# A change to a kernel

A Trainium2 kernel in raw Bass. Each change is traced through the code before it is run; then its result is given, and at the end why.

## The inputs

From the reference program:

~~~python
D_MODEL = 1024
BATCH = 1
SEQ = 512
DEPTH = 2
N_MIXERS = 2
N_DIFF_LAYERS = (DEPTH + 1) // 2
N_SWA_LAYERS = DEPTH // 2
DIFF_HEADS = 8
DIFF_HEAD_DIM = D_MODEL // DIFF_HEADS // 2
DIFF_Q_BLOCK = 128
SWA_Q_HEADS = 16
SWA_KV_HEADS = 4
SWA_GROUP = SWA_Q_HEADS // SWA_KV_HEADS
SWA_HEAD_DIM = D_MODEL // SWA_Q_HEADS
WINDOW = 128
SWA_BLOCK = WINDOW
ROPE_DIM = 64
ROPE_THETA = 10000.0
D_FF = 2816
CONV_WIDTH = 3
PLE_DIM = 256
EPS = 1e-6
DEPTH_2 = 1
CONV_CH = D_MODEL // 2
CONV_WIDTH_2 = 31
N_HEADS = 8
HEAD_DIM = 64
ATTN_WIDTH = N_HEADS * HEAD_DIM
D_FF_2 = ((8 * D_MODEL // 3 + 255) // 256) * 256
Q_BLOCK = 128
COL_SIZES = (2 * CONV_CH,
             ATTN_WIDTH,
             ATTN_WIDTH,
             ATTN_WIDTH,
             N_HEADS,
             D_MODEL,
             D_MODEL)
IN_COLS = sum(COL_SIZES)
COL_SPLITS = tuple(int(s) for s in np.cumsum(COL_SIZES)[:-1])
_drawn_inputs = setup_inputs
def setup_inputs(seed=0):
    out = dict(first_inputs(seed))
    for name, value in second_inputs(seed + 1).items():
        if name != "x":
            out[name + "_2"] = value
    return out
def setup_inputs(seed=0):
    import zlib
    import numpy as np
    out = dict(_drawn_inputs(seed))
    spreads = {}
    factors = {'ple_norm': 5.292,
     'swa_sinks': 8.0,
     'ffn_conv_b': 3.106,
     'g_mix_2': 5.589,
     'b_dw_2': 4.161,
     'g_conv_ln_2': 22.287,
     'b_conv_ln_2': 23.206,
     'g_q_2': 8.0,
     'g_k_2': 8.0,
     'g_ffn_2': 10.949}
    for name, (base, spread) in spreads.items():
        noise = np.random.default_rng([zlib.crc32(name.encode()), seed]).standard_normal(out[name].shape)
        drawn = base * np.exp(spread * noise) if base else spread * noise
        out[name] = __import__('jax').numpy.asarray(drawn.astype(out[name].dtype))
    for name, factor in factors.items():
        out[name] = (out[name] * factor).astype(out[name].dtype)
    return out
~~~

## The kernel

This version passes the check below. Parts that the changes do not touch are left out, as marked.

~~~python
from contextlib import ExitStack
import numpy as np
import concourse.bass as bass
from concourse import mybir
ALU = mybir.AluOpType
ACT = mybir.ActivationFunctionType
F32 = mybir.dt.float32
F32R = mybir.dt.float32r
I32 = mybir.dt.int32
AX = mybir.AxisListType.X
P = 128
T = 512
# ... lines 13 to 29 left out
STAGES = [("qk1a", 2, 2), ("v1", 8, 8), ("qk1", 14, 14), ("o1", 8, 8)]
for _l in range(3):
    if _l == 1:
        STAGES += [("kq2a", 2, 2), ("v2", 2, 4), ("kq2", 8, 8), ("o2", 8, 8)]
    if _l == 2:
        STAGES += [("a3", 8, 8), ("qk3a", 2, 2), ("v3", 4, 4), ("qk3", 6, 6), ("gb3", 8, 8), ("ao3", 4, 8),
# ... lines 36 to 40 left out
STAGE_BANKS = {"qk1a": (4, 5), "v1": (0, 1, 2, 3, 6, 2, 3, 0), "qk1": (1, 0),
               "kq2a": (4, 5), "v2": (2, 3, 6, 0), "kq2": (1, 0, 0, 0, 0, 0, 0, 0),
               "a3": (0, 1, 2, 3, 4, 5), "qk3a": (0, 1), "v3": (2, 3, 4, 5),
# ... lines 44 to 46 left out
for _name, _ns, _nt in STAGES:
# ... lines 48 to 50 left out
    _banks = STAGE_BANKS.get(_name, (0, 1, 2, 3))
# ... lines 52 to 120 left out
def tile_of(stage, i, j):
    banks = STAGE_BANKS.get(stage, (0, 1, 2, 3))
# ... lines 123 to 125 left out
def build(nc, xT, pT, posd, wts, par, con, lamd, outT):
    ctx = ExitStack()
    with ctx:
# ... lines 129 to 147 left out
        AR = sb("AR", [P, 9344])
# ... lines 149 to 175 left out
        def ar(off, n=1):
            v = AR[:, off:off + n * T]
            return v.rearrange("p (n t) -> p n t", n=n)
# ... lines 179 to 193 left out
        ident = f32(identR)
        one = ccon("ones")
        ones = one.broadcast_to((P, P))
        rC, rS = ar(0)[:, 0, :], ar(512)[:, 0, :]
        swap, qraw = ar(1024, 2), ar(2048, 2)
        prob = ar(3072, 4)
        OA = ar(5120, 8)
        us, cv, av = ar(0, 4), ar(2048, 4), ar(4096, 2)
        PT = ar(8192, 2)
        gt, gu, pp = ar(0, 2), ar(1024, 2), ar(4096, 8)
        atmp, prob3, qraw3, OA3 = ar(0, 6), ar(0, 4), ar(2048, 2), ar(3072, 4)
        G, t3, t6 = ar(0, 8), ar(4096, 2), ar(4096, 6)
        apad = AR[:, 5120:5120 + CT * PADW].rearrange("p (c t) -> p c t", c=CT)
        cvo = ar(7296, 4)
        frow = AR[0:8, 3072:3072 + 3 * T].rearrange("p (n t) -> p n t", n=3)
        angs = ar(0, 6)
        raw_ready = [sem(f"raw_ready{n}") for n in range(RAWS)]
        hi_ready = sem("hi_ready")
        lo_ready = sem("lo_ready")
        slab_done = sem("slab_done")
        tile_free = [sem(f"tile_free{n}") for n in range(BANKS)]
        par_in, con_in, pos_in, lam_in, p_in = (
            sem("par_in"), sem("con_in"), sem("pos_in"), sem("lam_in"), sem("p_in"))
        x_in = [sem(f"x_in{n}") for n in range(4)]
        consts_ready, swapped_ready = sem("consts_ready"), sem("swapped_ready")
        trig_ready = sem("trig_ready")
        sq_ready, sq_used = sem("sq_ready"), sem("sq_used")
        xhi_ready, x_split = sem("xhi_ready"), sem("x_split")
        ss_done, root_ready, r_ready = sem("ss_done"), sem("root_ready"), sem("r_ready")
        rcol_ready, rspread = sem("rcol_ready"), sem("rspread")
        vhi_ready, pad_ready = sem("vhi_ready"), sem("pad_ready")
# ... lines 225 to 254 left out
        dve_step, act_step = sem("dve_step"), sem("act_step")
        out_stored = sem("out_stored")
        block = ctx.enter_context(nc.Block())
        NORMS = ["attn0", "ffn0", "ple0", "attn1", "ffn1", "ple1", "final", "mix", "ffn2"]
        SPLITS = [n for n in NORMS if n != "mix"]
        GAIN = {"attn0": ("attn_norm", 0), "attn1": ("attn_norm", 8), "ffn0": ("ffn_norm", 0),
                "ffn1": ("ffn_norm", 8), "ple0": ("ple_norm", 0), "ple1": ("ple_norm", 8),
                "final": ("both", 0), "ffn2": ("g_ffn", 0)}
        BUF = {"attn0": 0, "ffn0": 1, "ple0": 1, "attn1": 0, "ffn1": 1, "ple1": 1, "final": 0, "ffn2": 0}
# ... lines 264 to 267 left out
        def padded(stage, B, src, t):
            nh = 4 if stage == "v2" else 8
# ... lines 270 to 294 left out
        AHEAD = {1: 1, 2: 2, 3: 1}
# ... lines 296 to 306 left out
        def finished(kind, g):
            if g < 0:
                return BEGUN[kind].get(g)
# ... lines 310 to 361 left out
        def _(pe):
# ... lines 363 to 392 left out
            def spread_norm(norm):
                pe.wait_ge(rcol_ready, NORMS.index(norm) + 1)
                src = {"mix": mixc[:, 0:TB], "final": mixc[:, TB:2 * TB]}.get(norm, rcol)
# ... lines 396 to 437 left out
            def values(stage, norm, slabs, width, parts, half=0, tell=True, halfway=None):
                hi, lo, _ = split_of(norm)
                kk = KC // slabs
                for q in parts:
                    s, slot, _ = slab_of(stage, 0, half * slabs + q)
                    weights(s)
                    for t in range(TB):
                        if q == 0:
                            open_tile(stage, 0, half * TB + t)
                        out = PS[:, tile_of(stage, 0, half * TB + t)[0], 0:width]
                        for k in range(q * kk, q * kk + kk):
                            c = (k - q * kk) * width
                            tk = slice(t * P, t * P + P)
                            w, v = whi[:, slot, c:c + width], wlo[:, slot, c:c + width]
                            last = mm3(out, hi[:, k, tk], lo[:, k, tk], w, v, k == 0, k == KC - 1)
                        if halfway and t == TB // 2 - 1:
                            halfway()
                    if tell:
                        last.then_inc(slab_done, 1)
# ... lines 457 to 480 left out
                        last = mm3(PS[:, tile_of(stage, 0, t)[0], :], whi[:, slot, c],
                                   wlo[:, slot, c], hi[:, k, :], lo[:, k, :], k == 0, k == KC - 1)
                        if k == KC - 1:
                            last.then_inc(slab_done, 1 + (t == 1 and meanwhile is not None))
            def all_values(kind):
                stage = f"v{kind}"
                for t in range(4, 8) if kind == 1 else range(4):
                    bank, before = tile_of(stage, 0, t)
                    pe.wait_ge(tile_free[bank], before + 2)
            def scores(kind, g):
                j, qb = g // 4, g % 4
                b = j % 2
# ... lines 493 to 500 stand in the diff
                    if kind == 3 and j == 0:
                        pe.wait_ge(cc_ready, 1)
                outs = []
                for s in range(2):
                    n = SC0[kind] + 2 * g + s
                    back = {1: 2, 2: 4, 3: 3}[kind]
                    if n >= back:
                        pe.wait_ge(exp_ready, n - back + 1)
                    if kind == 2 and g == 1 and s == 1:
                        bank, before = tile_of("kq2", 0, 0)
                        pe.wait_ge(tile_free[bank], before + 2)
                    rows, cols = slice(64 * s, 64 * s + 64), slice(qb * P, qb * P + P)
# ... lines 513 to 582 left out
                          h in (0, OFIRST), False)
                if h in (OFIRST - 1, 7):
                    pe.wait_ge(epsq_ready, 1 if h < OFIRST else 2)
                    rows = epsq[:, :].rearrange("p (h q) -> p h q", q=4)
                    for q in range(4):
                        last = mm(PS[0:8, 6, q * P:q * P + P], rows[:, :, q], ident, False, q == 3)
                last.then_inc(osum_done, 1)
            def spread_factor(h):
                pe.wait_ge(orinv_ready, 1 if h < OFIRST else 2)
                if h >= 2:
                    pe.wait_ge(onorm_ready, h - 1)
                row = CCOLS["ident"][0] + h
                mm(PS[:, spread_bank(h), :], con_sb[0:8, row:row + 1].broadcast_to((8, P)),
# ... lines 596 to 612 stand in the diff
                        scores(kind, g + AHEAD[kind])
                    if kind == 3 and g and finished(kind, g - 2) is not None:
                        head_spread(finished(kind, g - 2))
                    if piece(kind, g):
                        t, part, parts = piece(kind, g)
                        project_qk(PROJ[kind], norm, t - 2 if kind == 3 else t, part, parts)
                    if kind == 1:
                        if g % 4 == 1 and g > 4:
                            output_squares(g // 4 - 1)
                        for h in SPREAD.get(g, ()):
                            spread_factor(h)
                    transposes(kind, g)
                    if g and g % GROUP == 0:
# ... lines 626 to 659 left out
                    for m in range(4):
                        out = open_tile(stage, 0, 4 * q + m)
                        for k in range(2):
                            c = (2 * m + k) * P
                            last = mm3(out, whi[:, slot, c:c + P], wlo[:, slot, c:c + P],
                                       qkhi[:, 0, k, :], qklo[:, 0, k, :], k == 0, k == 1)
                    last.then_inc(slab_done, 1)
                hi, lo, ready = split_of(f"ple{l}")
                tiles(f"gate{l}", KC, hi, lo, KC, ready, f"ple{l}")
            first_pair("qk1a", "attn0")
            pe.wait_ge(consts_ready, 3)
            values("v1", "attn0", 4, T, (0,))
# ... lines 672 to 677 stand in the diff
            tiles("o1", KC, chunks(Bhi[0]), chunks(Blo[0]), KC, (o_split, 0), lead=3,
                  late=8 - OFIRST, meanwhile=lambda: [spread_factor(h) for h in range(OFIRST, 8)])
            feed_forward(0)
            embedding(0)
            first_pair("kq2a", "attn1", lambda: values("v2", "attn1", 2, 256, (0,), tell=False))
            norm_sum("attn1")
            values("v2", "attn1", 2, 256, (1,), halfway=lambda: spread_norm("attn1"))
            project_qk("kq2", "attn1", 0)
            attention(2, "attn1", ((1, 0, 1),))
            tiles("o2", KC, chunks(Bhi[0]), chunks(Blo[0]), KC, (o_split, 8))
            feed_forward(1)
            embedding(1)
            hi, lo, ready = split_of("final")
            tiles("a3", 4, hi, lo, KC, ready, lead=3)
# ... lines 692 to 694 left out
            tile("a3", 0, 4, hi, lo, KC, halfway=mix_sums)
            tile("a3", 0, 5, hi, lo, KC, halfway=lambda: spread_norm("mix"))
# ... lines 697 to 704 left out
            for t in range(6, 8):
                tile("a3", 0, t, hi, lo, KC)
            for t in range(2):
                project_qk("qk3a", "final", t)
            values("v3", "final", 4, T, (0,))
            head_sums(0)
            head_sums(1)
            values("v3", "final", 4, T, (1,))
            head_spread(0)
            head_spread(1)
            values("v3", "final", 4, T, (2, 3))
# ... lines 716 to 764 left out
        def _(act):
# ... lines 766 to 770 left out
            def used(stage, i, j, more=True):
                s, slot, half = slab_of(stage, i, j)
                act.wait_ge(slab_done, s + 1)
                if more:
                    high(s + RING, slot, half + RING // RAWS)
# ... lines 776 to 788 left out
            def root(norm):
                n = NORMS.index(norm)
                act.wait_ge(ss_done, n + 1)
                act.activation(rootc[:, :], PS[:, 7, 0:TB], ACT.Sqrt, scale=1.0 / D, bias=eps[:, 0:1])\
                   .then_inc(root_ready, 1)
# ... lines 794 to 798 left out
                    body(1)
                else:
                    with act.Fori(0, n) as i:
                        body(i)
            def residual(stage, norm, last=False):
                if norm:
                    act.wait_ge(r_ready, NORMS.index(norm))
                def body(i):
                    for j in range(4):
                        used(stage, i, j, not (last and i == 1))
                        if norm:
                            freed(stage, i, j)
# ... lines 811 to 819 stand in the diff
                            act.wait_ge(pad_ready, {"v2": 4, "v3": 8}[stage])
                    for t in range(TB):
                        bank, _ = tile_of(stage, 0, hf * TB + t)
                        if stage == "v1":
                            outs = [(Bhi[1][:, :].rearrange("p (k n) -> p k n", k=TB)
                                     [:, t, hf * T:hf * T + T], PS[:, bank, :])]
                        else:
                            outs = padded(stage, Bhi, PS[:, bank, 0:width], t)
                        for out, src in outs:
# ... lines 829 to 839 stand in the diff
                bank, _ = tile_of(stage, 0, t)
                if n >= 2:
                    act.wait_ge(rope_ready, n - 1)
                for to, of in ((0, 32), (32, 0), (64, 96), (96, 64)):
                    last = act.activation(swap[to:to + 32, n % 2, :], PS[of:of + 32, bank, :], ACT.Copy)
                last.then_inc(swap_ready, 1)
            def q_high(n, b, which):
                act.wait_ge(rope_ready, n + 1)
                act.activation(qkhi[:, b, which, :], qraw[:, n % 2, :], ACT.Copy,
                               scale=(QSCALE, 1.0)[which]).then_inc(qhi_ready, 1)
            def exps(kind, g):
                for s in range(2):
                    n = SC0[kind] + 2 * g + s
                    nb = band(kind, g % 4)[1]
                    act.wait_ge(max_ready, n + 1)
                    if g >= 2:
                        act.wait_ge(trans_done, PB0[kind] + HP[kind] * (g - 2)
                                    + (s + 1 if HP[kind] == 2 else 1))
                    total = sum1[:, g:g + 1] if kind == 1 and s == 0 else rsum[:, n % 4:n % 4 + 1]
                    act.activation(probs(kind)[:, 2 * (g % 2) + s, 0:nb * P],
                                   PS[:, score_bank(kind, n), 0:nb * P], ACT.Exp,
                                   bias=nmax[:, n % 4:n % 4 + 1], accum_out=total)\
                       .then_inc(exp_ready, 1)
                if kind == 2:
                    c = (SC0[2] + 2 * g) % 4
                    act.wait_ge(sdiff_ready, g + 1)
                    act.activation(rsum[:, 4 + c:6 + c], sdiff[:, c:c + 2], ACT.Exp)\
                       .then_inc(sink_ready, 1)
# ... lines 868 to 886 left out
            def output_root(last):
                act.wait_ge(osum_done, 8 if last else OFIRST)
                if last:
                    act.wait_ge(orinv_ready, 1)
                act.activation(acc[0:8, :], PS[0:8, 6, :], ACT.Sqrt, scale=1.0 / P)\
                   .then_inc(oroot_ready, 1)
            def normed_high(h):
                act.wait_ge(onorm_ready, h + 1)
                act.activation(chunks(Bhi[0])[:, h, :], OA[:, h, :], ACT.Copy, scale=gs[:, 0:1])\
                   .then_inc(ohi_ready, 1)
            def attention(kind):
                steps = 4 * PAIRS[kind]
# ... lines 899 to 905 stand in the diff
                        exps(kind, g + 1)
                    if kind == 3 and begun is not None:
                        head_square(begun)
                    if kind == 3 and halfway is not None:
                        head_high(halfway)
                    prob_high(kind, g)
                    if kind < 3 and begun is not None:
                        q_high(*place_of(kind, begun))
                    if kind == 2:
                        for c in OSPLIT.get(g, ()):
                            output_high(OA, c)
                    if g % 4 == 0 and g:
# ... lines 918 to 920 left out
                    if kind == 1:
                        for h in SPREAD.get(g, ()):
# ... lines 923 to 928 left out
                    if done is not None and kind < 3:
                        swap_halves(PROJ[kind], done, place_of(kind, done)[0])
                    if done is not None and kind == 3:
                        used(*qk3(done))
# ... lines 933 to 937 left out
            def feed_forward(l, last=False):
                root(f"ffn{l}")
                n0 = l * FC
                for p, n in enumerate(PARTS):
                    stage = f"up{l}.{p}"
                    def body(i):
                        for pair in range(2):
                            q = PART0[p] + 2 * i + pair
                            for u in range(2):
                                used(stage, i, 2 * pair + u)
# ... lines 948 to 969 left out
            def embedding(l, nxt):
                for q in range(2):
                    used(f"pp{l}", 0, q)
# ... lines 973 to 976 left out
                root(f"ple{l}")
                act.wait_ge(r_ready, NORMS.index(nxt))
                def body(i):
                    for j in range(4):
                        m = 4 * i + j
                        if m < 2:
                            used(f"gate{l}", i, j)
# ... lines 984 to 986 left out
                        act.wait_ge(ple_added, KC * l + m + 1)
                        square_and_high(nxt, m, j % 2)
                        if m >= 2:
                            used(f"gate{l}", i, j)
                rounds(2, body)
            def split_p(l):
                act.wait_ge(p_in, 16 * l + 16)
                for k in range(2):
                    act.activation(qkhi[:, 0, k, :], PT[:, k, :], ACT.Copy).then_inc(phi_ready, 1)
            def fetch_p(l):
                act.dma_start(PT, pT[l]).then_inc(p_in, 16)
            act.dma_start(par_sb[:, :], par).then_inc(par_in, 16)
            for q in range(4):
                act.dma_start(X[:, 2 * q:2 * q + 2, :], xT[:, 2 * q:2 * q + 2, :]).then_inc(x_in[q], 16)
            act.dma_start(con_sb[:, :], con).then_inc(con_in, 16)
            act.dma_start(AR[:, 0:T].bitcast(I32), posd).then_inc(pos_in, 16)
            act.dma_start(AR[:, 4096:4096 + 256], lamd).then_inc(lam_in, 16)
            act.wait_ge(par_in, 16)
            for m in range(KC):
                if m % 2 == 0:
# ... lines 1007 to 1020 stand in the diff
            output_square(7)
            output_root(True)
            for h in (6, 7):
                normed_high(h)
            residual("o1", "ffn0")
            fetch_p(0)
            feed_forward(0)
            embedding(0, "attn1")
            for t in range(2):
# ... lines 1030 to 1041 stand in the diff
            output_high(OA, 7)
            residual("o2", "ffn1")
            fetch_p(1)
            feed_forward(1)
            embedding(1, "final")
            act.activation(wfhi[:, :], cpar("w_f", 0, KC * 8), ACT.Copy).then_inc(phi_ready, 1)
            for m in range(KC):
                act.wait_ge(sq_used, KC * NORMS.index("mix") + m - 1)
                act.activation(sq[:, m % 2, :], X[:, m, :], ACT.Square, scale=cpar("final_norm", m))\
                   .then_inc(sq_ready, 1)
            for t in range(4):
# ... lines 1053 to 1061 stand in the diff
            act.wait_ge(f_lin, 1)
            own.step(act.activation(frow[:, 1, :], frow[:, 0, :], ACT.Abs))
            own.wait()
            own.step(act.activation(frow[:, 1, :], frow[:, 1, :], ACT.Exp, scale=-1.0))
            own.wait()
            act.activation(frow[:, 1, :], frow[:, 1, :], ACT.Ln, bias=1.0).then_inc(f_exp, 1)
            def head_square(t):
                act.wait_ge(rope_ready, QT0[3] + t + 1)
                if t >= 2:
                    act.wait_ge(hsum_done, t - 1)
                act.activation(sq[:, t % 2, :], qraw3[:, t % 2, :], ACT.Square).then_inc(hsq_ready, 1)
            def head_root(t):
                bank, _ = tile_of(*qk3(t))
# ... lines 1075 to 1082 left out
                act.wait_ge(tile_free[bank], before + 2)
                act.activation(qkhi[:, b, u, :], qraw3[:, u, :], ACT.Copy, scale=gs[:, 1 + u:2 + u])\
                   .then_inc(qhi_ready, 1)
            for t in range(2):
                used(*qk3(t))
                head_square(t)
            used("v3", 0, 0)
            for t in range(2):
                head_root(t)
            used("v3", 0, 1)
            act.wait_ge(cum_ready, 1)
            for r in (0, 64):
                ins = act.activation(cc[r:r + 8, :], frow[:, 0, :], ACT.Copy)
# ... lines 1096 to 1102 stand in the diff
            for c in range(4):
                output_high(OA3, c)
            for m in range(8):
                used("gb3", 0, m)
                freed("gb3", 0, m)
                act.activation(G[:, m, :], t3[:, m % 2, :], ACT.Sigmoid).then_inc(sig_ready, 1)
            for q in range(4):
                used("ao3", 0, q)
            def join_gate(m):
                used("gc3", 0, JOIN_SLAB["gate", m])
                freed("gc3", 0, JOIN_TILE["gate", m])
                act.activation(t6[:, m % 6, :], t6[:, m % 6, :], ACT.Sigmoid).then_inc(sig_ready, 1)
            def join_conv(q):
                used("gc3", 0, JOIN_SLAB["conv", q])
# ... lines 1117 to 1127 left out
            for m in (2, 3):
                used("gc3", 0, JOIN_SLAB["gate", m])
# ... lines 1130 to 1135 left out
            used("gc3", 0, JOIN_SLAB["gate", 4])
# ... lines 1137 to 1144 left out
            used("gc3", 0, JOIN_SLAB["gate", 5])
# ... lines 1146 to 1156 left out
        def _(dve):
# ... lines 1158 to 1183 left out
            def factor(norm):
                n = NORMS.index(norm)
                dve.wait_ge(root_ready, n + 1)
                dve.reciprocal(rcol[:, :], rootc[:, :]).then_inc(rcol_ready, 1)
                dve.wait_ge(rspread, n + 1)
                dve.tensor_copy(R[:, :], PS[:, 7, :]).then_inc(r_ready, 1)
                dve.wait_ge(r_ready, n + 1)
# ... lines 1191 to 1196 left out
            def residual(stage, norm):
                if norm:
                    clear_sum()
                def body(i):
                    for j in range(4):
                        m = 4 * i + j
                        done(stage, i, j)
                        bank, before = tile_of(stage, i, j)
                        tt(X[:, m, :], X[:, m, :], PS[:, bank, :], ALU.add)\
                            .then_inc(tile_free[bank], 1)
                        if norm:
                            low_and_add(norm, m, j % 2)
# ... lines 1209 to 1215 stand in the diff
                        if stage == "v1":
                            v = [b[:, :].rearrange("p (k n) -> p k n", k=TB)[:, t, hf * T:hf * T + T]
                                 for b in (Blo[1], Bhi[1])]
                            parts = [(v[0], PS[:, bank, :], v[1])]
                        else:
                            lo = padded(stage, Blo, PS[:, bank, 0:width], t)
                            hi = padded(stage, Bhi, PS[:, bank, 0:width], t)
                            parts = [(a, s, b) for (a, s), (b, _) in zip(lo, hi)]
                        for q, (out, src, hi) in enumerate(parts):
                            col = (mixc if stage == "v3" else rcol)[:, t:t + 1]
                            ins = stt(out, src, col, f32(hi), ALU.mult, ALU.subtract)
# ... lines 1227 to 1237 stand in the diff
                    v = b[:, 0:TB * nh * P].rearrange("p (k two c) -> p k two c", two=2, c=P)
                    for u in range(2):
                        dve.memset(f32(v[:, :, u, 64 - 64 * u:P - 64 * u]), 0.0).then_inc(pad_ready, 1)
            def rope(stage, t, n):
                bank, before = tile_of(stage, 0, t)
                b = n % 2
                dve.wait_ge(swap_ready, n + 1)
                if n >= 2:
                    dve.wait_ge(q_ready, n - 1)
                    dve.wait_ge(qhi_ready, n - 1)
                tt(qraw[:, b, :], PS[:, bank, :], rC, ALU.mult).then_inc(tile_free[bank], 1)
                own.step(tt(swap[:, b, :], swap[:, b, :], rS, ALU.mult))
                own.wait()
                dve.wait_ge(tile_free[bank], before + 2)
                tt(qraw[:, b, :], qraw[:, b, :], swap[:, b, :], ALU.add).then_inc(rope_ready, 1)
            def q_low(n, b, which):
                dve.wait_ge(qhi_ready, n + 1)
                stt(qklo[:, b, which, :], qraw[:, n % 2, :], (QSCALE, 1.0)[which],
                    f32(qkhi[:, b, which, :]), ALU.mult, ALU.subtract).then_inc(q_ready, 1)
            def maxima(kind, g):
                nb = band(kind, g % 4)[1]
                for s in range(2):
                    n = SC0[kind] + 2 * g + s
                    dve.wait_ge(score_done, n + 1)
                    src, c = PS[:, score_bank(kind, n), 0:nb * P], n % 4
                    if kind == 2:
                        own.step(dve.tensor_reduce(nmax[:, 4 + c:5 + c], src, AX, ALU.max,
                                                   negate=True))
                    else:
                        dve.tensor_reduce(nmax[:, c:c + 1], src, AX, ALU.max, negate=True)\
                            .then_inc(max_ready, 1)
                if kind == 2:
                    own.wait()
                    c = (SC0[2] + 2 * g) % 4
                    h = head_of(g // 4, 0)
                    minus_sinks = nsink[:, h:h + 5:4]
                    tt(nmax[:, c:c + 2], nmax[:, 4 + c:6 + c], minus_sinks, ALU.min)\
                        .then_inc(max_ready, 2)
                    dve.wait_ge(max_ready, SC0[2] + 2 * g + 2)
                    tt(sdiff[:, c:c + 2], nmax[:, c:c + 2], minus_sinks, ALU.subtract)\
                        .then_inc(sdiff_ready, 1)
            def normalise(kind, g):
                n = SC0[kind] + 2 * g
                nb = band(kind, g % 4)[1]
                pr, c, b = probs(kind), n % 4, 2 * (g % 2)
                dve.wait_ge(exp_ready, n + 2)
                if kind == 2:
                    dve.wait_ge(sink_ready, g + 1)
                    own.step(tt(rsum[:, c:c + 2], rsum[:, c:c + 2], rsum[:, 4 + c:6 + c], ALU.add))
                    own.wait()
                if kind == 1:
                    own.step(dve.reciprocal(rinv[:, c + 1:c + 2], rsum[:, c + 1:c + 2]))
                    own.wait()
                    own.step(stt(rinv[:, c:c + 1], sum1[:, g:g + 1], lam[:, 5:6], rinv[:, c + 1:c + 2],
                                 ALU.mult, ALU.mult))
                    own.wait()
                    stt(pr[:, b + 1, :], pr[:, b + 1, :], rinv[:, c:c + 1], pr[:, b, :],
                        ALU.mult, ALU.add).then_inc(prob_ready, 1)
                else:
                    own.step(dve.reciprocal(rinv[:, c:c + 2], rsum[:, c:c + 2]))
                    own.wait()
                    for s in range(2):
                        v = pr[:, b + s, 0:nb * P]
                        ts(v, v, rinv[:, c + s:c + s + 1], None, ALU.mult).then_inc(prob_ready, 1)
# ... lines 1302 to 1314 left out
                stt(chunks(Blo[0])[:, h, :], OA[:, h, :], gs[:, 0:1], f32(chunks(Bhi[0])[:, h, :]),
                    ALU.mult, ALU.subtract).then_inc(o_split, 1)
            def invert_output_root(last):
                dve.wait_ge(oroot_ready, 2 if last else 1)
                dve.reciprocal((acc if last else R)[0:8, :], acc[0:8, :]).then_inc(orinv_ready, 1)
            def square_sums(a, b):
                stt(epsq[:, a:b], sum1[:, a:b], P * EPS, sum1[:, a:b], ALU.mult, ALU.mult)\
                    .then_inc(epsq_ready, 1)
            def output_low(src, c):
                hi, lo = ((pthi[:, c, :], ptlo[:, c, :]) if src is OA3 else
                          (chunks(Bhi[0])[:, c, :], chunks(Blo[0])[:, c, :]))
                dve.wait_ge(ohi_ready, OP0[3 if src is OA3 else 2] + c + 1)
# ... lines 1327 to 1337 stand in the diff
                        head_inverse(halfway)
                    if g + AHEAD[kind] < steps:
                        maxima(kind, g + AHEAD[kind])
                    if kind == 3:
                        taps(TAPS_A_STEP[g % 4])
                    if kind < 3 and begun is not None:
                        rope(PROJ[kind], begun, place_of(kind, begun)[0])
                    if kind < 3 and halfway is not None:
                        q_low(*place_of(kind, halfway))
                    if kind == 3 and begun is not None:
                        head_scaled(begun)
                    if kind == 3 and halfway is not None:
                        if g:
                            head_norm(halfway)
                        head_low(halfway)
                    if kind == 1:
# ... lines 1354 to 1357 left out
                        for h in SPREAD.get(g, ()):
                            norm_output(h)
                        for h in SPREAD.get(g - 1, ()):
                            normed_low(h)
                    if g + 1 < steps:
                        normalise(kind, g + 1)
                    prob_low(kind, g)
                    if kind == 2:
                        for c in OSPLIT.get(g, ()):
                            output_low(OA, c)
            def feed_forward(l):
                factor(f"ffn{l}")
# ... lines 1370 to 1411 left out
            def embedding(l, nxt):
                factor(f"ple{l}")
# ... lines 1414 to 1438 left out
            for q in range(4):
                dve.wait_ge(x_in[q], 16)
                for m in (2 * q, 2 * q + 1):
                    low_and_add("attn0", m, m % 2)
# ... lines 1443 to 1445 left out
            for r in (0, 64):
                dve.tensor_copy(constS[r:r + 64, :, :], con_sb[64 - r:128 - r, 0:3 * P]
                                .rearrange("p (n c) -> p n c", n=3)).then_inc(swapped_ready, 1)
# ... lines 1449 to 1451 left out
            dve.wait_ge(pos_in, 16)
            A = angs
            MAGIC = 1.5 * 2.0 ** 23
            own.step(dve.tensor_copy(A[:, 1, :], A[:, 0, :].bitcast(I32)))
# ... lines 1456 to 1467 left out
                own.wait()
            own.step(ts(A[:, 1, :], A[:, 1, :], float(np.float32(3.1415925)),
                        float(np.float32(-3.1415925)), ALU.min, ALU.max))
            own.wait()
            own.step(ts(A[:, 2, :], A[:, 1, :], -1.0, None, ALU.mult))
            own.wait()
            own.step(tt(A[:, 2, :], A[:, 1, :], A[:, 2, :], ALU.max))
            own.wait()
            own.step(ts(A[:, 2, :], A[:, 2, :], -1.0, np.pi / 2, ALU.mult, ALU.add))
            dve.wait_ge(lam_in, 16)
            L = AR[:, 4096:4096 + 256].rearrange("p (a b c) -> p a b c", a=2, b=2)
            M = AR[:, 4608:4608 + 128].rearrange("p (a c) -> p a c", a=2)
# ... lines 1480 to 1485 stand in the diff
            own.step(ts(lam[:, 5:6], lam[:, 4:5], -LAM_INIT, None, ALU.add))
            own.step(ts(gs[:, 0:1], cpar("subln"), 1.0 - LAM_INIT, None, ALU.mult))
            own.step(ts(gs[:, 1:2], cpar("g_q"), QSCALE, None, ALU.mult))
            own.step(dve.tensor_copy(gs[:, 2:3], cpar("g_k")))
            own.step(ts(sinT[:, :], sinT[:, :], ccon("sign"), None, ALU.mult))
            own.wait()
            def rope_tables():
# ... lines 1493 to 1501 stand in the diff
            square_sums(4 * OFIRST, 32)
            invert_output_root(True)
            for h in (6, 7):
                norm_output(h)
            for h in (6, 7):
                normed_low(h)
            residual("o1", "ffn0")
            feed_forward(0)
            embedding(0, "attn1")
# ... lines 1511 to 1521 stand in the diff
            residual("o2", "ffn1")
            feed_forward(1)
            embedding(1, "final")
            own.step(dve.memset(apad[:, :, 0:TAPS - 1], 0.0))
            dve.wait_ge(phi_ready, 5)
            tt(wflo[:, :], cpar("w_f", 0, KC * 8), f32(wfhi[:, :]), ALU.subtract).then_inc(p_split, 1)
            own.step(dve.memset(R[:, :], 0.0))
            own.wait()
            for m in range(KC):
                c = KC * NORMS.index("mix") + m
                dve.wait_ge(sq_ready, c + 1)
                tt(R[:, :], R[:, :], sq[:, m % 2, :], ALU.add).then_inc(sq_used, 1)
# ... lines 1534 to 1567 left out
            def gate_a(q):
                b = 3 * (q % 2)
                dve.wait_ge(asig_ready, q + 1)
                bank, before = tile_of("a3", 0, 2 * q)
# ... lines 1572 to 1574 left out
            for q in range(4):
                if q >= 2:
                    dve.wait_ge(a_ready, q - 1)
                for u in (1, 0) if q < 3 else (0, 1):
                    done("a3", 0, 2 * q + u)
                    scaled(atmp[:, 3 * (q % 2) + u, :], "a3", 0, 2 * q + u)
# ... lines 1581 to 1598 left out
            zero_padding("v3")
# ... lines 1600 to 1621 left out
                stt(qklo[:, b, u, :], qraw3[:, u, :], gs[:, 1 + u:2 + u], f32(qkhi[:, b, u, :]),
                    ALU.mult, ALU.subtract).then_inc(q_ready, 1)
            head_scaled(1)
            taps(6)
            for t in range(2):
                head_inverse(t)
            taps(6)
            for t in range(2):
                head_norm(t)
            dve.wait_ge(cchi_ready, 1)
            for r in (32, 96):
                ins = tt(cc[r:r + 8, :], frow[:, 0, :], f32(cc[0:8, :]), ALU.subtract)
            ins.then_inc(cc_ready, 1)
# ... lines 1635 to 1641 stand in the diff
            for c in range(4):
                output_low(OA3, c)
            dve.wait_ge(o_split, 20)
            for m in range(8):
                done("gb3", 0, m)
                if m >= 2:
                    dve.wait_ge(sig_ready, 2 * KC + m - 1)
                scaled(t3[:, m % 2, :], "gb3", 0, m)
                taps(TAPS_A_TILE)
            dve.wait_ge(sig_ready, 3 * KC)
            def gate_attention(q):
                done("ao3", 0, q)
                for m in (2 * q, 2 * q + 1):
# ... lines 1655 to 1708 left out
def slabs_of(inputs):
# ... lines 1710 to 1745 left out
    for h in range(8):
        tiles(w, col(h))
        tiles(w, col(h, D))
        if h == 0:
            for hf in range(2):
                wide(w, slice(2 * D + hf * T, 2 * D + hf * T + T), 4)
# ... lines 1752 to 1837 left out
~~~

## The check

Each version is built for the chip and then run in the instruction-level simulator with its race detector on. The run must end, and the outputs must be finite and agree with the reference within bounds. A version can fail by a data race, a semaphore race, a deadlock, NaN or inf, wrong values, a read of memory that it has not written, or a refusal by the build. The simulator fills memory that was never written with NaN and refuses most reads of bytes that still belong to an earlier tile. The race detector takes semaphore waits and drains, with what follows from them, as order. Queue order serves between TensorE's matmuls and transposes, except in the row-tile case below; on another engine it does not order a compute instruction's write after an earlier compute instruction's read, whatever the distance. It also counts as data races, when nothing orders them, two engines on one PSUM bank and 32-partition quadrant, reads included; two matmuls from different row tiles of one tiling mode into one bank and quadrant; and two Pool instructions in which different Q7 cores both read or both write the same 16 partitions, the cores being counted from each operand's start partition. A wait on an engine's compute instruction covers its earlier compute instructions. Most reads of SBUF or PSUM bytes last written under another tensor's name are refused, padding included.

## Change 1, to the kernel above

~~~diff
--- before.py
+++ after.py
@@ -493,8 +493,9 @@
                 kb = j // 4 if kind == 2 else b
                 first, nb, masks = band(kind, qb)
                 if g == 0 and kind > 1:
+                    pe.wait_ge(swapped_ready, 2)
+                if g == {2: 1, 3: 0}.get(kind):
                     all_values(kind)
-                    pe.wait_ge(swapped_ready, 2)
                 if qb == 0:
                     pe.wait_ge(q_ready, QT0[kind] + {1: 2 * j + 2, 2: 2 if j == 0 else j + 3,
                                                      3: 2 * j + 2}[kind])
@@ -596,17 +597,16 @@
                    (R if h < OFIRST else acc)[0:8, :], True, True).then_inc(obc_done, 1)
             def attention(kind, norm, begin):
                 steps = 4 * PAIRS[kind]
-                if kind == 1:
+                if kind == 2:
                     scores(kind, 0)
                 for t, part, parts in begin:
                     project_qk(PROJ[kind], norm, t, part, parts)
                     if kind == 3 and part == 0:
                         head_sums(2)
-                if kind > 1:
-                    scores(kind, 0)
                 if kind == 2:
                     scores(kind, 1)
                 if kind == 3:
+                    scores(kind, 0)
                     head_spread(2)
                 for g in range(steps):
                     if g + AHEAD[kind] < steps:
@@ -672,6 +672,7 @@
             norm_sum("attn0")
             values("v1", "attn0", 4, T, (1,), halfway=lambda: spread_norm("attn0"))
             values("v1", "attn0", 4, T, (2, 3))
+            scores(1, 0)
             values("v1", "attn0", 4, T, range(4), half=1)
             attention(1, "attn0", ((0, 0, 1), (1, 0, 2)))
             output_squares(7)
@@ -811,9 +812,12 @@
                             square_and_high(norm, 4 * i + j, j % 2)
                 rounds(2, body)
             def values(stage, halves, slabs, width):
-                for hf in range(halves):
+                for hf in halves:
                     for q in range(2 if stage == "v3" else 0, slabs):
                         used(stage, 0, hf * slabs + q)
+                        if stage == "v1" and hf == 0 and q == 1:
+                            for t in range(2):
+                                q_high(t, 0, t)
                     if hf == 0:
                         act.wait_ge(rcol_ready, 1 + NORMS.index({"v1": "attn0", "v2": "attn1", "v3": "mix"}[stage]))
                         if stage != "v1":
@@ -829,11 +833,6 @@
                             col = (mixc if stage == "v3" else rcol)[:, t:t + 1]
                             last = act.activation(out, src, ACT.Copy, scale=col)
                         last.then_inc(vhi_ready, 1)
-                    if stage == "v1" and hf == 0:
-                        for t in range(2):
-                            swap_halves("qk1a", t, t)
-                        for t in range(2):
-                            q_high(t, 0, t)
             def swap_halves(stage, t, n):
                 if stage not in ("qk1a", "kq2a"):
                     used(stage, 0, t)
@@ -899,7 +898,8 @@
                 if kind == 3:
                     used(*qk3(3))
                     head_root(2)
-                exps(kind, 0)
+                if kind == 3:
+                    exps(kind, 0)
                 for g in range(steps):
                     begun, halfway = finished(kind, g - 1), finished(kind, g - 2)
                     if g + 1 < steps:
@@ -1007,14 +1007,17 @@
                     act.wait_ge(x_in[m // 2], 16)
                     high(m // 2, m // 2, m // 2 // RAWS)
                 square_and_high("attn0", m, m % 2)
+            for t in range(2):
+                used("qk1a", 0, t)
+                swap_halves("qk1a", t, t)
+            root("attn0")
             act.wait_ge(consts_ready, 4)
             act.activation(sinT[:, :], angs[:, 1, :], ACT.Sin).then_inc(trig_ready, 1)
             act.activation(cosT[:, :], angs[:, 2, :], ACT.Sin).then_inc(trig_ready, 1)
             act.activation(lam[:, 2:4], lam[:, 0:2], ACT.Exp).then_inc(trig_ready, 1)
-            root("attn0")
-            for t in range(2):
-                used("qk1a", 0, t)
-            values("v1", 2, 4, T)
+            values("v1", (0,), 4, T)
+            exps(1, 0)
+            values("v1", (1,), 4, T)
             swap_halves("qk1", 0, 2)
             q_high(*place_of(1, 0))
             attention(1)
@@ -1030,12 +1033,14 @@
                 used("kq2a", 0, t)
                 if t == 0:
                     root("attn1")
-            values("v2", 1, 2, 256)
-            for t in range(2):
                 swap_halves("kq2a", t, QT0[2] + t)
+            for q in range(2):
+                used("v2", 0, q)
             for t in range(2):
                 q_high(QT0[2] + t, 0, 1 - t)
+            values("v2", (0,), 0, 256)
             swap_halves("kq2", 0, QT0[2] + 2)
+            exps(2, 0)
             q_high(*place_of(2, 0))
             swap_halves("kq2", 1, QT0[2] + 3)
             attention(2)
@@ -1053,9 +1058,11 @@
                 used("a3", 0, t)
             act.wait_ge(mixc_ready, 1)
             act.activation(mixc[:, :], mixc[:, :], ACT.Sqrt).then_inc(root_ready, 2)
-            for t in range(4, 8):
-                used("a3", 0, t)
+            used("a3", 0, 4)
+            used("a3", 0, 5)
             for q in range(4):
+                if q >= 2:
+                    used("a3", 0, 4 + q)
                 freed("a3", 0, 2 * q + 1)
                 act.activation(atmp[:, 3 * (q % 2) + 2, :], atmp[:, 3 * (q % 2) + 1, :], ACT.Sigmoid)\
                    .then_inc(asig_ready, 1)
@@ -1096,7 +1103,7 @@
             ins.then_inc(cchi_ready, 1)
             for t in range(2):
                 head_high(t)
-            values("v3", 1, 4, T)
+            values("v3", (0,), 4, T)
             used(*qk3(2))
             head_square(2)
             attention(3)
@@ -1209,7 +1216,7 @@
                 rounds(2, 0, body)
             def values_low(stage, halves, width):
                 n0 = {"v1": 0, "v2": 2 * TB, "v3": 3 * TB}[stage]
-                for hf in range(halves):
+                for hf in halves:
                     for t in range(TB):
                         bank, _ = tile_of(stage, 0, hf * TB + t)
                         dve.wait_ge(vhi_ready, n0 + hf * TB + t + 1)
@@ -1227,11 +1234,6 @@
                             if q == 0 and len(parts) == 2:
                                 own.step(ins)
                         ins.then_inc(tile_free[bank], 1)
-                    if stage == "v1" and hf == 0:
-                        for t in range(2):
-                            rope("qk1a", t, t)
-                        for t in range(2):
-                            q_low(t, 0, t)
             def zero_padding(stage):
                 nh = 4 if stage == "v2" else 8
                 for b in (Bhi[1], Blo[1]):
@@ -1327,11 +1329,13 @@
                 tt(lo, src[:, c, :], f32(hi), ALU.subtract).then_inc(o_split, 1)
             def attention(kind):
                 steps = 4 * PAIRS[kind]
-                for g in range(AHEAD[kind]):
-                    maxima(kind, g)
+                if kind == 2:
+                    maxima(kind, 1)
                 if kind == 3:
+                    maxima(kind, 0)
                     head_norm(2)
-                normalise(kind, 0)
+                if kind > 1:
+                    normalise(kind, 0)
                 for g in range(steps):
                     begun, halfway = finished(kind, g - 1), finished(kind, g - 2)
                     if kind == 3 and g and halfway is not None:
@@ -1480,6 +1484,7 @@
             own.step(tt(M, L[:, :, 0, :], L[:, :, 1, :], ALU.mult))
             own.wait()
             dve.tensor_reduce(lam[:, 0:2], M, AX, ALU.add).then_inc(consts_ready, 1)
+            factor("attn0")
             dve.wait_ge(trig_ready, 3)
             own.step(tt(lam[:, 4:5], lam[:, 3:4], lam[:, 2:3], ALU.subtract))
             own.wait()
@@ -1493,9 +1498,15 @@
                 own.step(tt(rC, cosT[:, :], R[:, :], ALU.mult))
                 own.step(tt(rS, sinT[:, :], R[:, :], ALU.mult))
                 own.wait()
-            factor("attn0")
             rope_tables()
-            values_low("v1", 2, T)
+            for t in range(2):
+                rope("qk1a", t, t)
+            for t in range(2):
+                q_low(t, 0, t)
+            values_low("v1", (0,), T)
+            maxima(1, 0)
+            normalise(1, 0)
+            values_low("v1", (1,), T)
             rope("qk1", 0, 2)
             q_low(*place_of(1, 0))
             attention(1)
@@ -1511,11 +1522,12 @@
             zero_padding("v2")
             factor("attn1")
             rope_tables()
-            values_low("v2", 1, 256)
             for t in range(2):
                 rope("kq2a", t, QT0[2] + t)
             for t in range(2):
                 q_low(QT0[2] + t, 0, 1 - t)
+            values_low("v2", (0,), 256)
+            maxima(2, 0)
             rope("kq2", 0, QT0[2] + 2)
             attention(2)
             output_low(OA, 7)
@@ -1635,7 +1647,7 @@
             for t in range(2):
                 head_low(t)
             taps(10)
-            values_low("v3", 1, T)
+            values_low("v3", (0,), T)
             head_scaled(2)
             head_inverse(2)
             attention(3)
~~~

### Trace

1. The diff, in order.
- PE `scores`: the `swapped_ready` wait is separated from `all_values`, which moves to g == 1 for kind 2 and stays at g == 0 for kind 3.
- PE `attention`: scores(2, 0) goes ahead of the projections, scores(3, 0) stays after them, and scores(1, 0) leaves.
- PE main: scores(1, 0) goes between the halves of v1.
- ACT `values`: halves become a tuple. For v1, q_high(0) and q_high(1) follow the `used` of slab q == 1, and the swap_halves/q_high pair after half 0 goes.
- ACT `attention`: exps(kind, 0) stays for kind 3 only.
- ACT start: the `used` and swap_halves of qk1a, then root("attn0"), move ahead of the `consts_ready` wait and the two Sin activations. exps(1, 0) goes between the halves.
- ACT layer 2: swaps and q_high precede values("v2"), with the `used` calls outside; exps(2, 0) is added.
- ACT a3: `used` of slabs 6 and 7 moves into the q loop.
- DVE `values_low`: tuple, qk1a ropes removed.
- DVE `attention`: maxima and normalise are split by kind.
- DVE start: factor("attn0") moves before the `trig_ready` wait; ropes precede values_low; maxima(1, 0) and normalise(1, 0) go between the halves.
- DVE layer 2: the same pattern. The v3 calls only change their argument.

2. PE scores(1, 0). It waits `q_ready` at QT0[1] + 2, for which DVE q_low(0) and q_low(1) supply the increments. DVE reaches them after factor, rope_tables and the two ropes. factor needs `rspread`, given by PE in `values("v1", "attn0", 4, T, (1,), halfway=...)`, ahead of scores on PE. ACT q_high comes after the `used` of v1 slab 1, whose completion PE also gives before scores. No circle appears in these printed lines.

3. PE banks. v1 half 0 uses banks 0, 1, 2, 3, half 1 uses 6, 2, 3, 0, and qk1a uses 4, 5. Half 1's third and fourth reuses open after `tile_free` from vhi and the low pass of half 0. ACT and DVE both finish half 0 before half 1, and neither half 0 pass waits on half 1. `score_bank` is not printed, so the score banks cannot be fixed; `q_ready` does cover the ropes' reads of 4 and 5.

4. Could the moved root and factor deadlock? DVE: the reduce into lam[:, 0:2] raises `consts_ready`, then factor waits `root_ready`. ACT: qk1a slabs, swaps, then root waits `ss_done` 1. PE: first_pair, `consts_ready` 3, values part 0, norm_sum. ACT's later wait `consts_ready` 4 is met by the DVE increment before factor. DVE's `trig_ready` 3 follows ACT's Sin and Exp, which need nothing after factor. This closes.

5. ACT start, memory. The old order was Sin, Sin, Exp, root, `used`, then values half 0 and only after it swap_halves. The new order is:
`used("qk1a", 0, t)`, `swap_halves("qk1a", t, t)`, root, `act.wait_ge(consts_ready, 4)`, then `act.activation(sinT[:, :], angs[:, 1, :], ACT.Sin)` and `act.activation(cosT[:, :], angs[:, 2, :], ACT.Sin)`.
swap_halves writes `swap[to:to + 32, n % 2, :]`. With T = 512, `swap ... = ar(1024, 2)` is AR columns 1024 to 2047: swap 0 is 1024..1535, swap 1 is 1536..2047. `angs = ar(0, 6)` is columns 0 to 3071: angs 0 is 0..511, angs 1 is 512..1023, angs 2 is 1024..1535, angs 3 is 1536..2047. So swap 0 and angs 2 are the same bytes on all 128 partitions, since the four copies cover rows 0..31, 32..63, 64..95 and 96..127.

6. Is ACT's write of swap 0 ordered with DVE's work on angs 2? DVE writes it in `own.step(ts(A[:, 2, :], A[:, 1, :], -1.0, None, ALU.mult))`, rewrites it with the max, and rewrites it again with scale -1 and offset pi/2. These run after `low_and_add("attn0", ...)` for all eight chunks and after `pos_in`.
ACT's waits before the swap: n = 0 and 1 skip the `rope_ready` wait, and swap_halves skips its own `used` for qk1a. The `used` call waits `slab_done`, raised by PE's last qk1a matmul. PE issues first_pair before its `pe.wait_ge(consts_ready, 3)`, so that later wait puts nothing before the slab. The split inputs of qk1a need DVE's low_and_add, which precedes the angle program, so the chain ends too early to cover any angs write. The `consts_ready` 4 wait, raised after the angle program, now stands behind the swaps on ACT.

7. Does another wait on the reverse side make DVE hold its angs work until the swap? The printed angle lines wait `pos_in`, own steps and `lam_in`; none names `swap_ready`. `rope` waits `swap_ready`, but comes after factor. Some lines of the angle program are left out, yet a hold there would still leave the bytes shared. ACT's write and DVE's three writes and reads of AR 1024..1535 are therefore unordered. The Trainium skill's overview page states that engines run independently and are ordered only through semaphores, so no queue order serves here.

8. What would either interleaving give? If the swap lands first, DVE's angle values replace the swapped qk halves, and rope multiplies angles by rS. If it lands last, the cos activation reads projected halves instead of angles. No schedule gives both readers their data, so this overlap also damages values, on top of the race. The old code had all angs reads done by ACT before its own swap.

9. Layer 2. swap_halves("kq2a", ...) for QT0[2] + t waits `rope_ready`, so the earlier ropes' use of swap is covered; the tables are rebuilt from sinT and cosT.

10. a3 on ACT: q 0 and 1 touch tiles 1 and 3, released by the earlier slabs; q 2 and 3 take slabs 6 and 7 in turn, so every slab is still used once and in order.

11. Weighing. The overlap of swap 0 with angs 2 is met in the opening phase on every schedule, before any score is formed. ACT copies from PSUM into AR 1024..1535 while nothing orders DVE's angle writes there. The race detector should report that pair first; wrong cos and rope values would be the symptom behind it. The other moved blocks showed no earlier failure. The forecast is a data race in SBUF.

Verdict before the run: it fails with a data race (chance of passing: 3 in 100).

### Result

The version failed with a data race.

~~~text
RaceCondition: Single-core race (core 0)
WRITE(AR) without proper synchronization with prior op READ(AR) which is DVE instruction #40, but this WRITE is only synchronized with DVE instructions through #28.
Prior Instruction I-13358 : DVE TensorScalarPtr wait:S[dve_step]>=11 out=[dt.float32@AR_set+512:[[9344, 128], [1, 512]]] in=[dt.float32@AR_set+1536:[[9344, 128], [1, 512]], -0.00000030199159795074593, dt.float32@AR_set+512:[[9344, 128], [1, 512]]] op0=AluOpType.mult reverse0=False op1=AluOpType.add reverse1=False apply_transpose=False is_tensor_scalar_addr=False is_scalar_tensor_tensor=True is_tensor_tensor_scan=False negate_second_output=False  update:S[dve_step]++1
Current Instruction I-9961 : ACT Activation out=[dt.float32@AR_set+1536:[[9344, 32], [1, 512]]] in=[dt.float32@PS_set+133632:[[4096, 32], [1, 512]], 0, 1, 0] func=ActivationFunctionType.Copy 
~~~

## Trying a fix

Steps 5 and 6 found it: the message's ACT write at AR 1536 is swap 1 over angs 3, the neighbour pair, read by DVE #40, while ACT was ordered only through #28. The swaps must follow `consts_ready` 4 and the completed Sin reads.

~~~diff
--- before.py
+++ after.py
@@ -1010,5 +1010,4 @@
             for t in range(2):
                 used("qk1a", 0, t)
-                swap_halves("qk1a", t, t)
             root("attn0")
             act.wait_ge(consts_ready, 4)
@@ -1016,4 +1015,7 @@
             act.activation(cosT[:, :], angs[:, 2, :], ACT.Sin).then_inc(trig_ready, 1)
             act.activation(lam[:, 2:4], lam[:, 0:2], ACT.Exp).then_inc(trig_ready, 1)
+            act.wait_ge(trig_ready, 3)
+            for t in range(2):
+                swap_halves("qk1a", t, t)
             values("v1", (0,), 4, T)
             exps(1, 0)
~~~

`consts_ready` 4 covers DVE's angle program, and ACT's wait for `trig_ready` 3 covers its own Sin read of angs 2, which queue order alone would not. DVE runs factor without the swaps and its ropes only wait for them, so no circle arises. The early scores and layer 2 swaps keep their place; unseen score banks and a fault hidden behind the first one remain the main risk. Chance of passing: 80 in 100.

The patched version passed the check.

The run confirms that the moved swaps close the race; it was in the simulator, not on a chip. This cures the fault and keeps the early root, factor and scores(1, 0), but gives up running the qk1a swaps ahead of the Sin work. The cause's "must follow" holds only while the views share columns: `angs` on columns that nothing else uses then would keep the early swaps.

## Why change 1 failed

The check's rule decides: semaphore waits and drains, with what follows from them, give order, and queue order on ACT does not put a write after its own earlier read.

Before the change the swaps were ordered after both the angle program and the Sin reads. They stood after `act.wait_ge(consts_ready, 4)` and after the `rcol_ready` wait, whose increment came from a factor that DVE began only after `trig_ready` 3.

A chip would be harmed too (not run): as step 8 shows for swap 0 and angs 2, either order of the writes leaves one reader with the wrong data, and the Trainium skill's overview calls unsynchronised access to the same memory a real hazard.

The trace in hindsight. The forecast was right. Steps 5 to 7 decided it: swaps issued before the `consts_ready` 4 wait, onto columns of `angs`, with a slab wait that ends too early.

Step 11 is false in "should report that pair first", meaning swap 0 with angs 2. The reported pair is swap 1 with angs 3, an overlap that step 5's ranges contain but the trace never followed.

Step 3 is false in "Half 1's third and fourth reuses": half 1 uses 6, 2, 3, 0, so its second, third and fourth tiles reuse banks 2, 3 and 0.

The result settles that nothing held the angle program back against the swap, which step 7 had left partly to left-out lines. Step 3's score banks also rested on left-out lines; the patched version answers them only for the check.

To carry over. When engine work is moved ahead of a wait, compute the column ranges of every scratch view it writes against views of the same buffer that another engine still uses, and check how far the remaining waits reach on that engine.
